# A change to a kernel

A Trainium2 kernel in raw Bass. Each change is traced through the code before it is run; then its result is given, and at the end why.

## The inputs

From the reference program:

~~~python
D_MODEL = 1024
BATCH = 1
SEQ = 1024
DEPTH = 1
CTX_LEN = 256
GRID_W = 64
D_MIX = D_MODEL
HEAD_DIM = 64
D_ATTN = D_MIX // 2
N_Q_HEADS = D_ATTN // HEAD_DIM
N_KV_HEADS = 2
Q_PER_KV = N_Q_HEADS // N_KV_HEADS
D_KV = N_KV_HEADS * HEAD_DIM
D_LRU = D_MIX - D_ATTN
LRU_BLOCKS = 8
LRU_BLOCK = D_LRU // LRU_BLOCKS
CONV_W = 4
CONV_PAD_LEFT = 2
RG_C = 8.0
ROPE_THETA = 10000.0
ROPE_FREQS = HEAD_DIM // 4
Q_BLOCK = 128
D_IN = D_ATTN + 2 * D_KV + 2 * D_LRU
PEER_HEADS = 8
PEER_NKEYS = 128
PEER_N = PEER_NKEYS * PEER_NKEYS
PEER_DKEY = 256
PEER_TOPK = 16
PEER_CHUNK = 128
N_MOD = 6
EPS = 1e-6
kernel_name = "hybrid_rglru_gqa_peer_prefix_dit"
_drawn_inputs = setup_inputs
def setup_inputs(seed: int = 0) -> dict:
    key = jax.random.key(seed)
    ks = jax.random.split(key, 26)
    f32 = jnp.float32
    def nrm(k, shape, scale):
        return jax.random.normal(k, shape, f32) * scale
    def gain(k, n):
        return 1.0 + 0.02 * jax.random.normal(k, (DEPTH, n), f32)
    a0 = jax.random.uniform(ks[25], (DEPTH, 2, D_LRU), f32, 0.9, 0.999)
    rg_lambda = jnp.log(a0) - jnp.log1p(-a0)
    return {
        "x": nrm(ks[0], (BATCH, SEQ, D_MODEL), 1.0),
        "c": nrm(ks[1], (BATCH, D_MODEL), 1.0),
        "ctx": nrm(ks[2], (BATCH, CTX_LEN, D_MODEL), 1.0),
        "c_ctx": nrm(ks[3], (D_MODEL,), 1.0),
        "w_mod": nrm(ks[4], (DEPTH, D_MODEL, N_MOD * D_MODEL), 0.5 * D_MODEL ** -0.5),
        "b_mod": nrm(ks[5], (DEPTH, N_MOD * D_MODEL), 0.01),
        "g_pre_mix": gain(ks[6], D_MODEL),
        "g_post_mix": gain(ks[7], D_MODEL),
        "g_pre_ffn": gain(ks[8], D_MODEL),
        "g_post_ffn": gain(ks[9], D_MODEL),
        "w_in": nrm(ks[10], (DEPTH, D_MODEL, D_IN), D_MODEL ** -0.5),
        "q_norm_g": gain(ks[11], HEAD_DIM),
        "k_norm_g": gain(ks[12], HEAD_DIM),
        "conv_w": nrm(ks[13], (DEPTH, CONV_W, D_LRU), CONV_W ** -0.5),
        "conv_b": nrm(ks[14], (DEPTH, D_LRU), 0.01),
        "rg_wa": nrm(ks[15], (DEPTH, 2, LRU_BLOCKS, LRU_BLOCK, LRU_BLOCK), LRU_BLOCK ** -0.5),
        "rg_ba": nrm(ks[16], (DEPTH, 2, D_LRU), 0.01),
        "rg_wi": nrm(ks[17], (DEPTH, 2, LRU_BLOCKS, LRU_BLOCK, LRU_BLOCK), LRU_BLOCK ** -0.5),
        "rg_bi": nrm(ks[18], (DEPTH, 2, D_LRU), 0.01),
        "rg_lambda": rg_lambda,
        "w_out": nrm(ks[19], (DEPTH, D_MIX, D_MODEL), D_MIX ** -0.5),
        "peer_wq": nrm(ks[20], (DEPTH, D_MODEL, PEER_HEADS * PEER_DKEY), D_MODEL ** -0.5),
        "peer_subkeys": nrm(ks[21], (DEPTH, PEER_HEADS, 2, PEER_NKEYS, PEER_DKEY // 2), (PEER_DKEY // 2) ** -0.5),
        "peer_u": nrm(ks[22], (DEPTH, PEER_N, D_MODEL), D_MODEL ** -0.5),
        "peer_v": nrm(ks[23], (DEPTH, PEER_N, D_MODEL), D_MODEL ** -0.5),
    }
def setup_inputs(seed=0):
    import zlib
    import numpy as np
    out = dict(_drawn_inputs(seed))
    spreads = {}
    factors = {'g_post_ffn': 8.0, 'q_norm_g': 8.0, 'k_norm_g': 8.0, 'rg_ba': 8.0, 'rg_bi': 6.926}
    for name, (base, spread) in spreads.items():
        noise = np.random.default_rng([zlib.crc32(name.encode()), seed]).standard_normal(out[name].shape)
        drawn = base * np.exp(spread * noise) if base else spread * noise
        out[name] = __import__('jax').numpy.asarray(drawn.astype(out[name].dtype))
    for name, factor in factors.items():
        out[name] = (out[name] * factor).astype(out[name].dtype)
    return out
~~~

## The kernel

This version passes the check below. Parts that the changes do not touch are left out, as marked.

~~~python
from contextlib import ExitStack
import numpy as np
import concourse.bass as bass
from concourse import mybir
ALU = mybir.AluOpType
ACT = mybir.ActivationFunctionType
AX = mybir.AxisListType.X
F32 = mybir.dt.float32
U32 = mybir.dt.uint32
P = 128
D = 1024
KT = D // P
# ... lines 13 to 15 left out
NTOK = NX + NC_
HD = 64
NQ, NKV = 8, 2
D_ATTN = NQ * HD
D_KV = NKV * HD
# ... lines 21 to 29 left out
KEYS = CTX + SEQ
# ... lines 31 to 43 left out
ATT_T = 3 * NQ
# ... lines 45 to 51 left out
OUT_AT, ROWS_AT, HXT_AT, Q_AT = 35, 43, 46, 48
# ... lines 53 to 60 left out
QZ_ROW = 2 * 512 + 2 * HD
# ... lines 62 to 69 left out
    def link(self, ins):
        self.step(ins)
        self.sync()
# ... lines 73 to 75 left out
def layer(nc, t):
    with ExitStack() as ctx:
# ... lines 78 to 81 left out
        ident = sb("ident", [P, P])
# ... lines 83 to 98 left out
        small = sb("small", [P, 64])
# ... lines 100 to 124 left out
        cosr = view(NTOK * HD, NTOK, HD)
        sinr = view(NTOK * HD, NTOK, HD)
        junk = view(D)
        at[0] = max(at[0], lru_at + 5 * LW + 1)
        tabs = view(4 * NTOK * HD, 4, NTOK, HD)
        gq = view(2 * HD, 2, HD)
# ... lines 131 to 169 left out
        pr = view(KEYS)
        pT = view(KEYS, NTOK, P)
        qc = view(4 * P, 4, P)
        lc = view(4 * P, 4, P)
        att = view(4 * P, 4, P)
        at[0] = 0
        wo = view(KT * D, KT, D)
# ... lines 177 to 182 left out
        q_half, z_half = xm_new[:, 0:512], xm_new[:, 512:1024]
        late_q = wo[:, 0:4, :].rearrange("p a b -> p (a b)").rearrange("p (t n) -> p t n", t=KT)
        late_z = wo[:, 4:8, :].rearrange("p a b -> p (a b)").rearrange("p (t n) -> p t n", t=KT)
        mix = pr[:, 0:D]
        sq = pT.rearrange("p t n -> p (t n)")[:, 0:D]
        hxT = view(KT * P, KT, P)
        sel = view(SELS * QP, SELS, QP)
        hot = view(2 * QP)
        wT = view(P)
        idxf = view(P)
        ff = hxT.rearrange("p t n -> p (t n)")
        h_in = [hxT, xm_next.rearrange("p (t n) -> p t n", t=KT)]
# ... lines 195 to 200 stand in the diff
        pairs = cand[:, 0:2 * PAIRS].rearrange("p (h n) -> p h n", h=2)
        pabu = cand[:, 0:P].bitcast(U32).rearrange("p (a h k) -> p a h k", a=2, h=4)
        pab = cand[:, 0:P].rearrange("p (a h k) -> p a h k", a=2, h=4)
        selv = cand[:, P:2 * P].rearrange("p (a h k) -> p a h k", a=2, h=4)
        q_tok = pr[:, 0:D]
        q_T = pT[:, 0:8, :]
        oneh = mix.rearrange("p (h k a) -> p h k a", h=4, k=TOPK)
        ixu = sb("ixu", [P, PH, 2, TOPK], U32)
        posu = sb("posu", [P, PH, TOPK], U32)
        idx_u = sb("idx_u", [P, SLOTS], U32)
        idx_v = [view(P).bitcast(U32) for _ in range(2)]
        assert at[0] <= ATT_AT
        psum = ctx.enter_context(nc.psum_tensor("psum", [P, 8 * 512], F32))
        def bank(b, n=1):
            return psum[:, 512 * b:512 * (b + n)]
        hx_cur = bank(6, 2)
        ffn = bank(4, 2)
        wT_ps = bank(4)[:, 0:P]
        idxT_ps = bank(2)[:, 0:P]
        def kv_bank(m):
            return bank(5 if m % 2 else 4).rearrange("p (t c) -> p t c", t=2)
# ... lines 222 to 228 stand in the diff
            if isinstance(c, int) and c == 0:
                return j
            return SLOTS + LEAD + 3 * RUN * (j // (2 * RUN)) + j % (2 * RUN) - STRIDE
        def v_place(c, j):
            if j < LEAD or isinstance(c, int) and c == NX - 1:
                return SLOTS + j
            if j < SLOTS - TAIL:
                return SLOTS + LEAD + 3 * RUN * ((j - LEAD) // RUN) + 2 * RUN + (j - LEAD) % RUN
            return SLOTS + LEAD + MIXED + j - (SLOTS - TAIL)
        def landed(eng, c, place):
            r = slot(c, place)
            eng.wait_ge(got[r], 16 * ((c * STRIDE + place) // RING + 1))
# ... lines 241 to 246 left out
        S = {n: sem(n) for n in (
            "filled", "passed", "w_qz_loaded", "norm_sq", "norm_var", "norm_sd", "h_stored0", "h_stored1", "raw_q_ready", "raw_z_ready", "raw_q_out", "raw_z_out", "lam_ready", "mod_cols", "vec_chain", "act_chain", "pool_chain", "c_loaded",
            "gains_loaded", "wm_loaded0", "wm_loaded1", "wm_loaded2", "wm_loaded3", "wm_used",
            "acc_loaded", "staged_in0", "staged_in1", "mod_summed", "mod_rows", "mod_out",
            "silu_ready", "tanh_c", "g1_ready", "a2_ready", "b2_ready", "g2_ready",
            "modT_ready", "kvl_loaded", "x_loaded", "x_sq",
            "x_var", "x_sd", "xn_ready", "xT_first", "xT_ready", "hT_vec", "hT_act", "kv_ready", "lru_ready",
            "l_out", "k_sq", "k_var", "k_sd", "krot_ready", "kT_ready",
            "aq_sq", "aq_var", "aq_sd", "aq_rot", "aq_turned", "aq_moved",
            "dstaged0", "dstaged1", "dstaged2", "dmod_used", "tabs_made", "tab_stored",
            "h_in0", "h_in1",
            "q_half_stored", "z_half_stored",
            "hx_moved", "qz_loaded",
            "ff_free", "s_used", "k_staged", "tab_loaded", "lruw_loaded", "bd_loaded",
# ... lines 261 to 268 stand in the diff
            "u_used", "v_used",
            "gelu_in", "gelu_tanh", "w_ready", "wT_ready", "sel_ready", "ffn_sq", "ffn_var",
            "ffn_sd", "ffn_out",  "out_ready", "out_stored")}
        got = [sem(f"got{r}") for r in range(RING)]
        block = ctx.enter_context(nc.Block())
        def wait(eng, name, val):
            if isinstance(val, int) and val <= 0:
                return
            eng.wait_ge(S[name], val)
        @block.sync
        def _(sp):
            for i, name in enumerate(("c", "c_ctx")):
# ... lines 281 to 296 left out
            for i, name in enumerate(("q_norm_g", "k_norm_g")):
                sp.dma_start(gq[:, i, :], t[name].broadcast_to([P, HD])).then_inc(S["tab_loaded"], 16)
# ... lines 299 to 318 left out
            def load_bd():
                sp.wait_ge(S["filled"], 4)
                for d in range(2):
                    for g, w in enumerate(("rg_wa", "rg_wi")):
# ... lines 323 to 338 left out
            for a in range(2):
                sp.dma_start(qz_scr[:, :, D + HD * a:D + HD * a + HD].rearrange("c p d -> p c d"),
# ... lines 341 to 362 left out
            def load_wo(kt, loaded):
                if kt < 4:
                    for kv in range(NKV):
                        o = (kv * NQ // NKV + kt) * HD
                        sp.dma_start(wo[64 * kv:64 * kv + 64, kt, :], t["w_out"][o:o + HD]).then_inc(S[loaded], 16)
                else:
                    sp.dma_start(wo[:, kt, :], t["w_out"][kt * P:kt * P + P]).then_inc(S[loaded], 16)
# ... lines 370 to 386 left out
            def load_l(n):
                sp.wait_ge(S["out_half"], 2 * n)
                sp.dma_start(lc, l_scr[:, :, n * P:n * P + P].rearrange("f p c -> p f c")).then_inc(S["l_loaded"], 16)
# ... lines 390 to 396 left out
            def load_x(n):
                wait(sp, "xm_moved", n)
                sp.dma_start(xm_new, t["xin"][n + NC_])\
                    .then_inc(S["xc_loaded"], 16)
# ... lines 401 to 410 left out
            sp.wait_ge(S["out_half"], 2)
# ... lines 412 to 445 left out
        def _(pool):
            ch = Chain(pool, S["pool_chain"])
            ch.link(nc.gpsimd.memset(ident[:, :], 0.0))
            ch.link(nc.gpsimd.affine_select(out=ident[:, :], in_=ident[:, :], compare_op=ALU.not_equal, fill=1.0,
# ... lines 450 to 544 left out
        def _(act):
# ... lines 546 to 548 left out
            A(csil, ccol, ACT.Tanh, scale=0.5).then_inc(S["tanh_c"], 1)
# ... lines 550 to 555 left out
            def x_mod(m, latent):
# ... lines 557 to 560 left out
                for kt in range(KT):
                    ins = A(tokens(m)[:, kt, P:2 * P], psum[:, D + kt * P:D + (kt + 1) * P], ACT.Identity,
                            scale=modc[:, sc_, kt:kt + 1], bias=modc[:, sh_, kt:kt + 1])
                ins.then_inc(S["hT_act"], 1)
            def k_square(m):
                act.wait_ge(S["kv_ready"], m + 1)
                wait(act, "krot_ready", m)
# ... lines 568 to 571 left out
            def move_l(m):
                for f in range(LF):
                    act.wait_ge(S["lru_ready"], LF * m + f + 1)
                    dst = XL[:, f, m * 256 + PADL + GAP:m * 256 + PADL + GAP + 256] if m else XL[:, f, PADL:PADL + CTX]
                    A(dst, bank(6 + f % 2)[:, 0:256], ACT.Copy).then_inc(S["l_out"], 1)
            def pair(m):
# ... lines 578 to 588 left out
                if m == 1:
                    act.wait_ge(S["aq_turned"], 1)
                    A(qc, bank(4).rearrange("p (j c) -> p j c", j=4), ACT.Copy).then_inc(S["aq_moved"], 1)
                    act.wait_ge(S["raw_z_ready"], 1)
                    A(Z0, bank(6).rearrange("p (f c) -> p f c", f=LF), ACT.Copy).then_inc(S["raw_z_out"], 1)
                    act.wait_ge(S["raw_z_out"], 1)
                    A(zt, Z0, ACT.Square, scale=GELU_C ** 0.5).then_inc(S["z_sq"], 1)
                if m == 2:
                    act.wait_ge(S["z_in"], 1)
                    A(zt, zt, ACT.Tanh, scale=GELU_K).then_inc(S["z_tanh"], 1)
# ... lines 599 to 609 left out
            def gate_r(k):
                d = k % 2
                act.wait_ge(S["gates_r"], k + 1)
                wait(act, "lru_m", k - 1)
                A(tr[d], psum[:, 0:LW], ACT.Tanh, scale=0.5, bias=lrub[:, d, 0, k // 2:k // 2 + 1])\
                    .then_inc(S["r_out"], 1)
            def gate_a(k):
                d = k % 2
                wait(act, "lru_free", k - 1)
                act.wait_ge(S["r_out"], k + 1)
                ch.link(A(av[d], tr[d], ACT.Exp, scale=kcol(k), bias=kcol(k)))
                A(bv[d], av[d], ACT.Square)
                A(tr[d], tr[d], ACT.Tanh, scale=kcol(k), bias=kcol(k)).then_inc(S["lru_a"], 1)
            def gate_i(k):
                d = k % 2
                act.wait_ge(S["gates_i"], k + 1)
                A(ti[d], psum[:, 0:LW], ACT.Tanh, scale=0.5, bias=lrub[:, d, 1, k // 2:k // 2 + 1])\
# ... lines 627 to 633 left out
            A(lt[:, 1, :], lt[:, 0, :], ACT.Exp, scale=-1.0).then_inc(S["lam_exp"], 1)
            for m in range(1, NTOK // 2 - 1):
                pair(m)
            last_pair(NTOK // 2 - 1)
            def lru_clamp(f):
                for d in range(2):
                    act.wait_ge(S["lru_m"], 2 * f + d + 1)
                    ch.step(A(bv[d], bv[d], ACT.Relu, scale=-1.0))
            def lru_roots():
                ch.sync()
                for d in range(2):
                    A(bv[d], bv[d], ACT.Sqrt, scale=0.25).then_inc(S["lru_s"], 1)
            def probs(n, h):
                a, b = 44 + h % 2, 46 + h % 2
                act.wait_ge(S["negmax_ready"], n * NQ + h + 1)
# ... lines 649 to 654 stand in the diff
                    act.wait_ge(S["qz_loaded"], 16 * n)
                else:
                    act.wait_ge(S["raw_q_out"], 1)
                    act.wait_ge(S["raw_z_out"], 2)
                A(q_sq, raw_q, ACT.Square).then_inc(S["aq_sq"], 1)
                A(z_sq, raw_z, ACT.Square, scale=GELU_C ** 0.5).then_inc(S["z_sq"], 1)
            def shape_raw(n):
                act.wait_ge(S["z_in"], n + 1)
                A(z_sq, z_sq, ACT.Tanh, scale=GELU_K).then_inc(S["z_tanh"], 1)
                act.wait_ge(S["aq_var"], n + 1)
                A(small[:, 16:24], small[:, 16:24], ACT.Sqrt).then_inc(S["aq_sd"], 1)
            def move_raw(n):
                act.wait_ge(S["aq_turned"], n + 1)
                A(qc, bank(3).rearrange("p (j c) -> p j c", j=4), ACT.Copy).then_inc(S["aq_moved"], 1)
            def move_late(c):
                act.wait_ge(S["raw_q_ready"], c + 1)
                if c > 1:
                    act.wait_ge(S["xm_moved"], 1)
                if c > 2:
                    act.wait_ge(S["q_half_stored"], 16 * (c - 2))
                A(raw_q if c == 1 else q_half, bank(4), ACT.Copy).then_inc(S["raw_q_out"], 1)
                act.wait_ge(S["raw_z_ready"], c + 1)
                if c > 2:
                    act.wait_ge(S["z_half_stored"], 16 * (c - 2))
                A(qz[:, 512:1024] if c == 1 else z_half, bank(5), ACT.Copy).then_inc(S["raw_z_out"], 1)
            def attention(n, cols, behind):
                probs(n, 0)
                for h in range(NQ):
                    for g in range(3):
# ... lines 684 to 698 stand in the diff
                act.wait_ge(S["out_half"], 2 * n + 2)
                A(sq, psum[:, 0:D], ACT.Square, accum_out=small[:, 48:49]).then_inc(S["norm_sq"], 1)
                if n:
                    A(mix, psum[:, 0:D], ACT.Copy)
                act.wait_ge(S["norm_var"], 2 * n + 1)
                A(small[:, 49:50], small[:, 49:50], ACT.Sqrt).then_inc(S["norm_sd"], 1)
                cols(ROWS_AT)
                act.wait_ge(S["xm_ready"], n + 1)
                A(sq, xm_new, ACT.Square, accum_out=small[:, 48:49]).then_inc(S["norm_sq"], 1)
                act.wait_ge(S["norm_var"], 2 * n + 2)
                A(small[:, 49:50], small[:, 49:50], ACT.Sqrt).then_inc(S["norm_sd"], 1)
                cols(HXT_AT)
# ... lines 711 to 714 left out
                if n == 0:
                    act.wait_ge(S["hxT_ready"], 1)
                    A(hxT[:, 0:4, :], bank(2).rearrange("p (t n) -> p t n", t=4), ACT.Copy)\
                        .then_inc(S["hxT_out"], 1)
                    act.wait_ge(S["hxT_ready"], 2)
                    A(hxT[:, 4:KT, :], bank(3).rearrange("p (t n) -> p t n", t=4), ACT.Copy)\
                        .then_inc(S["hxT_out"], 1)
                else:
                    A(hxT, bank(2, 2).rearrange("p (t n) -> p t n", t=KT), ACT.Copy).then_inc(S["hxT_out"], 1)
                def move_q(i):
                    cols(Q_AT + 3 * i + 3)
                    act.wait_ge(S["q_ready"], 4 * n + i + 1)
                    A(q_tok[:, 512 * (i % 2):512 * (i % 2) + 512], bank(i), ACT.Copy).then_inc(S["q_out"], 1)
                def move_qT(u):
# ... lines 729 to 732 left out
                    A(q_T, bank(2 * u, 2).rearrange("p (t n) -> p t n", t=8), ACT.Copy).then_inc(S["qT_out"], 1)
                if n == 0:
                    for i in range(4):
                        move_q(i)
                        act.wait_ge(S["qT_ready"], i + 1)
                        A(q_T[:, 4 * (i % 2):4 * (i % 2) + 4, :], bank(i).rearrange("p (t n) -> p t n", t=4),
                          ACT.Copy).then_inc(S["qT_out"], 1)
# ... lines 740 to 746 left out
            def move_weights(c):
                act.wait_ge(S["wT_ready"], c + 1)
                ch.link(A(wT, wT_ps, ACT.Copy))
            def columns(c, lo, hi):
                for j in range(lo, hi):
                    i, n = j // QUADS, QP * (j % QUADS) + j // QUADS
                    act.wait_ge(S["v_used"], c * SLOTS + j + 1 - SELS) if j >= SELS else None
                    A(sel[:, j % SELS, :], hot[:, QP - 1 - i:2 * QP - 1 - i], ACT.Copy, scale=wT[:, n:n + 1])\
# ... lines 755 to 758 left out
            def move_sum(c):
                act.wait_ge(S["v_used"], (c + 1) * SLOTS)
                act.wait_ge(S["ff_free"], c + 1)
                A(ff, ffn, ACT.Copy).then_inc(S["ffn_out"], 1)
# ... lines 763 to 769 left out
            def gelu(c):
                act.wait_ge(S["gelu_in"], c + 1)
                A(gx, gx, ACT.Tanh, scale=GELU_K).then_inc(S["gelu_tanh"], 1)
# ... lines 773 to 781 left out
            def lead_columns(c, lo):
                if c + 2 < NX:
                    columns(c, lo, RAW_AT)
                    open_raw(c + 2)
                    columns(c, RAW_AT, SHAPE_AT)
                    shape_raw(c + 2)
                    columns(c, SHAPE_AT, LEAD)
                    move_raw(c + 2)
                else:
                    columns(c, lo, LEAD)
            def none(b):
                pass
# ... lines 794 to 804 stand in the diff
            act.wait_ge(S["kT_ready"], NTOK // 2)
            gate_a(1)
            gate_i(1)
            act.wait_ge(S["mod_out"], 1)
            probs(0, 0)
            for f in range(LF - 1):
                a = 2 * f
                lru_clamp(f)
                if f:
                    move_pv(a - 1)
                lru_roots()
                gate_r(a + 2)
# ... lines 817 to 829 left out
            move_pv(NQ - 3)
            lru_roots()
            for h in (NQ - 2, NQ - 1):
                for g in range(3):
                    move_pT(h, g)
                if h + 1 < NQ:
                    probs(0, h + 1)
                else:
                    act.wait_ge(S["g1_ready"], 1)
                    A(ff, bank(2, 2), ACT.Copy).then_inc(S["g1_moved"], 1)
# ... lines 840 to 878 left out
        def _(dve):
# ... lines 880 to 887 left out
            def x_norm(m):
# ... lines 889 to 893 left out
                ch.link(V.reciprocal(small[:, 4:6], small[:, 2:4]))
# ... lines 895 to 906 left out
            def key_norm(m):
# ... lines 908 to 910 left out
                ch.link(V.tensor_reduce(small[:, 16:20], kswp.rearrange("p (h d) -> p h d", d=HD), AX, ALU.add))
                ch.link(V.tensor_scalar(small[:, 16:20], small[:, 16:20], 1.0 / HD, EPS, ALU.mult, ALU.add))
                dve.sem_inc(S["k_var"], 1)
            def key_rope(m):
                kv = kv_bank(m)
                dve.wait_ge(S["k_sd"], m + 1)
                ch.link(V.reciprocal(small[:, 32:36], small[:, 16:20]))
                for t_ in range(2):
                    ch.step(V.tensor_tensor(
                        kk.rearrange("p (h t d) -> p t h d", h=2, t=2)[:, t_],
                        kv[:, t_, 0:D_KV].rearrange("p (h d) -> p h d", h=2),
                        small[:, 32 + 2 * t_:34 + 2 * t_].unsqueeze(2).broadcast_to([P, 2, HD]), ALU.mult))
                ch.sync()
                wait(dve, "kT_ready", m)
# ... lines 925 to 933 left out
                ch.link(V.tensor_tensor(k3, k3, cos_.unsqueeze(1).broadcast_to([P, 2, 2 * HD]), ALU.mult))
# ... lines 935 to 938 left out
            def query_norm(n, sq, at_):
                dve.wait_ge(S["aq_sq"], n + 1)
                ch.link(V.tensor_reduce(small[:, at_:at_ + NQ], sq.rearrange("p (h d) -> p h d", d=HD), AX, ALU.add))
                ch.link(V.tensor_scalar(small[:, at_:at_ + NQ], small[:, at_:at_ + NQ], 1.0 / HD, EPS,
                                        ALU.mult, ALU.add))
                dve.sem_inc(S["aq_var"], 1)
            def query_rope(n, raw, at_, cos_, sin_, qk_, swp, rot):
                dve.wait_ge(S["aq_sd"], n + 1)
                ch.link(V.reciprocal(small[:, at_ + 16:at_ + 24], small[:, at_:at_ + NQ]))
                heads = "p (h d) -> p h d"
                ch.link(V.tensor_tensor(
                    qk_.rearrange(heads, d=HD), raw.rearrange(heads, d=HD),
                    small[:, at_ + 16:at_ + 24].unsqueeze(2).broadcast_to([P, NQ, HD]), ALU.mult))
                def half_of(ap, which):
                    return ap.rearrange("p (h x s f) -> p h x s f", x=2, s=2, f=16)[:, :, :, which, :]
                for hf_ in range(2):
                    tb = sin_.rearrange("p (x s f) -> p x s f", x=2, s=2)[:, :, hf_, :]
                    ch.step(V.tensor_tensor(half_of(swp, hf_), half_of(qk_, 1 - hf_),
                                            tb.unsqueeze(1).broadcast_to([P, NQ, 2, 16]), ALU.mult))
                ch.sync()
                q3 = qk_.rearrange(heads, d=HD)
                ch.link(V.tensor_tensor(q3, q3, cos_.unsqueeze(1).broadcast_to([P, NQ, HD]), ALU.mult))
# ... lines 961 to 1013 left out
            def shape_raw(n):
# ... lines 1015 to 1018 left out
                dve.wait_ge(S["l_loaded"], 16 * n)
# ... lines 1020 to 1040 left out
            for i in range(2):
                scale, shift = (modc[:, 2 * i + o, :].rearrange("p (g j) -> p g j", g=2) for o in range(2))
                ch.step(V.scalar_tensor_tensor(scale, cols[:, i, 2:4, :], 1.0,
# ... lines 1044 to 1049 left out
            for i in range(2):
                g = gq[:, i, :]
                ch.step(V.tensor_tensor(tabs[:, 2 * i], cosr, g.unsqueeze(1).broadcast_to([P, NTOK, HD]), ALU.mult))
# ... lines 1053 to 1069 left out
            ch.link(V.reciprocal(lt[:, 2, :], lt[:, 2, :]))
# ... lines 1071 to 1105 left out
                y, g = hf(f)[:, lx], Z0[:, f, :]
                if f == LF - 1:
                    ch.link(V.tensor_tensor(lc[:, f, :], y[:, 0:P], hb[:, CTX + GAP:CTX + GAP + P], ALU.add))
                    ch.link(V.scalar_tensor_tensor(lc[:, f, :], lc[:, f, :], 0.5, g, ALU.mult, ALU.mult))
                    dve.sem_inc(S["lc_first"], 1)
                ch.link(V.tensor_tensor(y, y, hb[:, lx], ALU.add))
                if f < LF - 1:
                    ch.link(V.scalar_tensor_tensor(lc[:, f, :], y[:, 0:P], 0.5, g, ALU.mult, ALU.mult))
                    dve.sem_inc(S["lc_first"], 1)
                dve.sem_inc(S["lru_out"], 1)
            def negmax(n, h):
                a = 44 + h % 2
                dve.wait_ge(S["scores_ready"], n * NQ + h + 1)
# ... lines 1119 to 1136 stand in the diff
            def variance(count, at_, sq, var):
                dve.wait_ge(S[sq], count)
                V.tensor_scalar(small[:, at_ + 1:at_ + 2], small[:, at_:at_ + 1], 1.0 / D, EPS,
                                ALU.mult, ALU.add).then_inc(S[var], 1)
            def rstd(count, at_, sd):
                dve.wait_ge(S[sd], count)
                ch.link(V.reciprocal(small[:, at_ + 2:at_ + 3], small[:, at_ + 1:at_ + 2]))
            def top16(lists):
                passed = S["passed"]
                def each(op, alone=True):
                    for vals, idx, src, scratch in lists:
                        ch.step(op(vals, idx, src, scratch))
                    if alone:
# ... lines 1150 to 1156 left out
            def retrieve(n, u, between):
                if n:
                    dve.wait_ge(S["s_ready"], 2 * n + u + 1)
                for j in range(2):
# ... lines 1161 to 1176 left out
                    top16([(top[:, TOPK * (h + i):TOPK * (h + i + 1)], posu[:, h + i, :], pairs[:, i, :],
# ... lines 1178 to 1205 left out
            def route(n, between):
                retrieve(n, 0, between)
                retrieve(n, 1, lambda: None)
                t3 = top.rearrange("p (h k) -> p h k", k=TOPK)
# ... lines 1210 to 1212 left out
            def post_first():
# ... lines 1214 to 1217 left out
                dve.wait_ge(S["xc_loaded"], 16)
# ... lines 1219 to 1231 left out
            def post(n, fill, mix_at, xm_at):
                fill(mix_at)
                variance(2 * n + 1, 48, "norm_sq", "norm_var")
                fill(mix_at + 2)
# ... lines 1236 to 1238 left out
                dve.wait_ge(S["xc_loaded"], 16 * n + 16)
                ch.link(V.tensor_tensor(xm_new, xm_new, mix, ALU.add))
                dve.sem_inc(S["xm_ready"], 1)
                fill(xm_at)
                variance(2 * n + 2, 48, "norm_sq", "norm_var")
                fill(xm_at + 2)
# ... lines 1245 to 1250 left out
            def gates(n):
# ... lines 1252 to 1254 left out
                ch.link(V.reciprocal(small[:, 56:64], small[:, 56:64]))
# ... lines 1256 to 1284 left out
            def filler(c):
                done = [0]
                def fill(upto):
                    hi = min(upto, SLOTS)
                    u_slots(c, done[0], hi)
                    done[0] = max(done[0], hi)
                return fill
            def none(j):
                pass
            negmax(0, 0)
            dve.wait_ge(S["mod_rows"], 1)
            dve.wait_ge(S["gains_loaded"], 48)
            V.scalar_tensor_tensor(rows[:, :], bank(6, 2), one_a2[:, 0:1], rows[:, :], ALU.add, ALU.mult)\
                .then_inc(S["mod_out"], 1)
# ... lines 1299 to 1305 stand in the diff
                    lru_scan(a)
# ... lines 1307 to 1317 stand in the diff
                    negmax(0, a + 2)
                    lru_in(a + 3)
            post_first()
            take_hx()
            copy(xm_cur, xm_new)
            dve.sem_inc(S["xm_moved"], 1)
            route(0, lambda: None)
            open_raw(1)
            fill = filler(0)
            fill(2)
            gates(0)
            shape_raw(1)
            fill(4)
            turn_indices(0)
            attention(1, fill, IN_FIRST)
            post(1, fill, MIX_FIRST, XM_FIRST)
            fill(SLOTS)
# ... lines 1335 to 1342 left out
            for k in range(NX - 2):
                fill = filler(k + 1)
                fill(2)
                gates(k + 1)
                attention(k + 2, fill, IN_LOOP)
                post(k + 2, fill, MIX_AT, XM_AT)
                fill(SLOTS)
# ... lines 1350 to 1369 left out
        def _(pe):
            M = nc.tensor.matmul
            T = nc.tensor.transpose
            pe.wait_ge(S["filled"], 2)
            def x_transpose(m):
                pe.wait_ge(S["xn_ready"], m + 1)
                for tt in range(2):
                    for kt in range(KT):
                        ins = T(psum[:, tt * D + kt * P:tt * D + (kt + 1) * P], xp[:, tt, kt * P:(kt + 1) * P],
                                ident[:, :])
                    ins.then_inc(S["xT_ready" if tt else "xT_first"], 1)
            def gate(k, g):
# ... lines 1382 to 1386 left out
                else:
                    wait(pe, "i_out", k)
                for o in range(0, LW, 512):
                    w = min(512, LW - o)
                    ins = M(psum[:, o:o + w], lhsT=bd[:, (2 * d + g) * LF + f, :], rhs=cu(f)[:, o:o + w],
                            start=True, stop=True)
                ins.then_inc(S["gates_i" if g else "gates_r"], 1)
            def mod_sum():
                pe.wait_ge(S["mod_summed"], 1)
                pe.wait_ge(S["dmod_used"], 4 * DSTAGE)
                for i in range(2):
                    for g, b in ((G1, 0), (B2, 2), (A2, 4), (G2, 6)):
                        ins = M(bank(6 + i)[g:g + QP, :], lhsT=ones[:, 0:QP], rhs=acc[:, b + i, :],
                                start=True, stop=True)
                ins.then_inc(S["mod_rows"], 1)
            def keys(m, tt):
                if tt:
                    pe.wait_ge(S["hT_act"], m + 1)
                else:
                    pe.wait_ge(S["hT_vec"], m + 1)
                    wait(pe, "k_staged", m - 1)
                    if m == 2:
                        pe.wait_ge(S["aq_moved"], 1)
                for kt in range(KT):
                    ins = M(kv_bank(m)[:, tt, :], lhsT=tokens(m)[:, kt, tt * P:tt * P + P],
# ... lines 1412 to 1414 left out
            def first_q():
                pe.wait_ge(S["w_qz_loaded"], 32)
                pe.wait_ge(S["k_staged"], 1)
                for kt in range(KT):
                    ins = M(bank(4), lhsT=tokens(1)[:, kt, 0:P], rhs=w_q[:, kt, :],
                            start=(kt == 0), stop=(kt == KT - 1))
                ins.then_inc(S["raw_q_ready"], 1)
            def turn_q(n, rot, b):
                pe.wait_ge(S["aq_rot"], n + 1)
                for j in range(4):
                    ins = T(bank(b)[:, j * P:(j + 1) * P], rot[:, j * P:(j + 1) * P], ident[:, :])
                ins.then_inc(S["aq_turned"], 1)
            def first_z():
                pe.wait_ge(S["l_out"], 2 * LF - 1)
                for f in range(LF):
                    for kt in range(KT):
                        ins = M(bank(6)[:, f * P:f * P + P], lhsT=w_z[:, kt, f * P:f * P + P],
                                rhs=tokens(1)[:, kt, 0:P], start=(kt == 0), stop=(kt == KT - 1))
                ins.then_inc(S["raw_z_ready"], 1)
            def recurrent(m, f):
                pe.wait_ge(S["hT_vec"], m + 1)
                pe.wait_ge(S["hT_act"], m + 1)
                wait(pe, "l_out", LF * m + f - 1)
# ... lines 1438 to 1440 left out
                for kt in range(KT):
                    ins = M(bank(6 + f % 2)[:, 0:256], lhsT=w_kvl[:, kt, o:o + P], rhs=tokens(m)[:, kt, :],
                            start=(kt == 0), stop=(kt == KT - 1))
                ins.then_inc(S["lru_ready"], 1)
            def turn_keys(m):
                pe.wait_ge(S["krot_ready"], m + 1)
                for tt in range(2):
                    ins = T(kv_bank(m)[:, 0, tt * P:tt * P + P], krot[:, tt * P:tt * P + P], ident[:, :])
# ... lines 1449 to 1474 left out
            for g in range(4):
                M(bank(4)[QP * g:QP * g + QP, :], lhsT=ones[0:1, 0:QP], rhs=bmod[0:1, 512 * g:512 * g + 512],
                  start=True, stop=False)
            for kt in range(KT):
# ... lines 1479 to 1482 left out
                for g in range(4):
                    ins = M(bank(4)[QP * g:QP * g + QP, :], lhsT=sil32[:, kt, :],
                            rhs=wm(kt)[:, 512 * g:512 * g + 512], start=False, stop=(kt == KT - 1))
            ins.then_inc(S["wm_used"], 1)
            pe.wait_ge(S["mod_cols"], 1)
            for j in range(4):
                ins = T(bank(6)[:, j * P:(j + 1) * P], rowm[:, j * P:(j + 1) * P], ident[:, :])
            ins.then_inc(S["modT_ready"], 1)
            pe.wait_ge(S["kvl_loaded"], 16)
            pe.wait_ge(S["mod_cols"], 2)
            for m in range(NTOK // 2 - 1):
                pair(m)
            last_pair(NTOK // 2 - 1)
# ... lines 1496 to 1515 stand in the diff
                if kt == 0:
                    pe.wait_ge(S["i_out"], 2 * LF)
                    pe.wait_ge(S["wo_first"], 16 * 7)
# ... lines 1519 to 1525 stand in the diff
                    ins = M(bank(i), lhsT=att[:, kt, :] if kt < 4 else lc[:, kt - 4, :],
                            rhs=wo[:, kt, 512 * i:512 * i + 512], start=(kt == 0), stop=(kt == 3))
                    if kt == 3:
                        ins.then_inc(S["out_half"], 1)
            def scores(n, h):
                if h == 0:
                    pe.wait_ge(S["aq_moved"], n + 1)
                    wait(pe, "idxT_copied", n)
                wait(pe, "probs_ready", n * NQ + h)
                o, at_ = 64 * (h % 2), score_at(n)
                for b in range(0, KEYS, 512):
                    w = min(512, KEYS - b)
                    ins = M(psum[:, at_ + b:at_ + b + w], lhsT=qc[o:o + 64, h // 2, :], rhs=kT[o:o + 64, b:b + w],
                            start=True, stop=True)
                ins.then_inc(S["scores_ready"], 1)
            def attention(n, fill, behind):
                scores(n, 0)
                for h in range(NQ):
# ... lines 1544 to 1551 stand in the diff
                        wait(pe, "pt_out", n * ATT_T + l)
# ... lines 1553 to 1567 stand in the diff
            def late_raw(c):
                b = c % 2
                if c == 1:
                    pe.wait_ge(S["w_qz_loaded"], 64)
                pe.wait_ge(S["h_in%d" % b], 16 * ((c + 1) // 2))
                wait(pe, "raw_q_out", c - 1)
                for kt in range(KT):
                    ins = M(bank(4), lhsT=h_in[b][:, kt, :], rhs=late_q[:, kt, :], start=(kt == 0), stop=(kt == KT - 1))
                ins.then_inc(S["raw_q_ready"], 1)
                pe.wait_ge(S["raw_z_out"], c)
                for f in range(LF):
                    for kt in range(KT):
                        ins = M(bank(5)[:, f * P:f * P + P], lhsT=late_z[:, kt, f * P:f * P + P], rhs=h_in[b][:, kt, :],
                                start=(kt == 0), stop=(kt == KT - 1))
                ins.then_inc(S["raw_z_ready"], 1)
            def spread(b, r, ready):
                for i in range(2):
                    ins = M(bank(b + i), lhsT=ident[r:r + 1, r:r + 1].broadcast_to([1, P]),
                            rhs=rows[r:r + 1, 512 * i:512 * i + 512], start=True, stop=True)
# ... lines 1587 to 1608 stand in the diff
                    spread(2, G1, "g1_ready")
                    fill(ROWS_AT)
                    pe.wait_ge(S["xm_ready"], n + 1)
                    spread(2, A2, "a2_ready")
                    spread(0, B2, "b2_ready")
                else:
                    spread(4, A2, "a2_ready")
                    spread(6, B2, "b2_ready")
                fill(HXT_AT)
                for kt in range(KT):
                    if n == 0 and kt == 0:
                        pe.wait_ge(S["hx_ready"], 1)
                    elif kt == 0 or n == 0 and kt == 4:
# ... lines 1622 to 1624 left out
                    ins = T(psum[:, 1024 + kt * P:1024 + (kt + 1) * P], hx_new[:, kt * P:(kt + 1) * P], ident[:, :])
                ins.then_inc(S["hxT_ready"], 1)
                fill(Q_AT)
# ... lines 1628 to 1632 left out
                def q(i):
                    for kt in range(KT):
                        fill(Q_AT + 3 * i + kt // 3)
                        if n == 0 and i == 0 and kt == 4:
                            pe.wait_ge(S["hxT_out"], 2)
                        ins = M(bank(i), lhsT=hxT[:, kt, :], rhs=wq[:, kt, 512 * i:512 * i + 512],
                                start=(kt == 0), stop=(kt == KT - 1))
                    ins.then_inc(S["q_ready"], 1)
                def turn_keyed(u):
                    fill(QT_AT[u])
                    pe.wait_ge(S["q_out"], 4 * n + 2 * u + 2)
                    for j in range(8):
                        ins = T(bank(2 * u + j // 4)[:, (j % 4) * P:(j % 4 + 1) * P], q_tok[:, j * P:(j + 1) * P],
                                ident[:, :])
                    ins.then_inc(S["qT_ready"], 1)
                def compare(u):
                    fill(S_AT[u])
                    pe.wait_ge(S["qT_out"], 2 * n + u + 3)
                    for j in range(8):
                        ins = M(similar(u, j), lhsT=q_T[:, j, :], rhs=skT[:, 8 * u + j, :], start=True, stop=True)
                    ins.then_inc(S["s_ready"], 1)
                def turn_first(i):
                    pe.wait_ge(S["q_out"], i + 1)
                    for j in range(4):
                        ins = T(bank(i)[:, j * P:(j + 1) * P], q_tok[:, (4 * (i % 2) + j) * P:(4 * (i % 2) + j + 1) * P],
                                ident[:, :])
                    ins.then_inc(S["qT_ready"], 1)
                def compare_first(i):
                    pe.wait_ge(S["qT_out"], i + 1)
                    for j in range(4):
                        ins = M(bank(i)[:, j * NK:(j + 1) * NK], lhsT=q_T[:, 4 * (i % 2) + j, :],
# ... lines 1664 to 1680 left out
            def turn_weights(c):
                wait(pe, "ffn_out", c)
                pe.wait_ge(S["w_ready"], c + 1)
                T(wT_ps, wt, ident[:, :]).then_inc(S["wT_ready"], 1)
            def turn_indices(n):
                pe.wait_ge(S["idx_ready"], 2 * n + 2)
                T(idxT_ps, idxf, ident[:, :]).then_inc(S["idxT_ready"], 1)
            def v_slots(c, lo, hi):
                for j in range(lo, hi):
# ... lines 1690 to 1692 left out
                    for b in range(2):
                        ins = M(bank(4 + b)[QP * q:QP * q + QP, :], lhsT=sel[:, j % SELS, :],
# ... lines 1695 to 1705 left out
            for s in range(2 * LF):
                if s == NQ - 2:
                    out_first(0)
# ... lines 1709 to 1712 left out
                if s == NQ - 2:
                    out_first(4)
                    out_first(5)
# ... lines 1716 to 1718 left out
                if s == NQ - 1:
                    pe.wait_ge(S["probs_ready"], NQ)
                    spread(2, G1, "g1_ready")
                    out_first(6)
                values(s)
                if s == NQ - 2:
                    out_first(1)
# ... lines 1726 to 1747 left out
            for k in range(NX - 2):
                done = [LEAD]
                def fill(b):
                    hi = min(LEAD + b // RUN * RUN, SLOTS)
                    v_slots(k, done[0], hi)
                    done[0] = max(done[0], hi)
                attention(k + 2, fill, none)
                post(k + 2, fill)
                fill(SLOTS)
# ... lines 1757 to 1771 left out
def _rope_tables():
    f = np.float32
    nf = HD // 4
# ... lines 1775 to 1778 left out
    cos = np.stack([cos, cos], 2).reshape(SEQ, HD)
    sin = np.stack([-sin, sin], 2).reshape(SEQ, HD)
    cos = np.concatenate([np.ones((CTX, HD), f), cos])
    sin = np.concatenate([np.zeros((CTX, HD), f), sin])
    return [np.ascontiguousarray(a.reshape(NTOK, P, HD).transpose(1, 0, 2).astype(f)) for a in (cos, sin)]
# ... lines 1784 to 1812 left out
~~~

## The check

Each version is built for the chip and then run in the instruction-level simulator with its race detector on. The run must end, and the outputs must be finite and agree with the reference within bounds. A version can fail by a data race, a semaphore race, a deadlock, NaN or inf, wrong values, a read of memory that it has not written, or a refusal by the build. The simulator fills memory that was never written with NaN and refuses most reads of bytes that still belong to an earlier tile.

## Change 1, to the kernel above

~~~diff
--- before.py
+++ after.py
@@ -195,6 +195,7 @@
         q_sq, q_rot = pr[:, 0:512], pr[:, 512:1024]
         z_sq = pT[:, 0:LF, :]
         act_, gx, wt, gate, top = (view(SLOTS) for _ in range(5))
+        tok = top
         cand = pT[:, 8:10, :].rearrange("p t n -> p (t n)")
         cnd2 = att
         tv = pr[:, D:D + 4 * TOPK].rearrange("p (i a k) -> p i a k", i=2, a=2)
@@ -222,7 +223,11 @@
         def score_at(n):
             return 512 * 3 if isinstance(n, int) and n == 0 else 0
         def first_pv(h):
-            return bank(6 + h % 2)[0:64, 2 * P:3 * P]
+            return bank(6 + h % 2)[:, 2 * P:2 * P + HD]
+        def pair_at(n, i):
+            if n == 0:
+                return bank(7 if i == 3 else 6)[:, 3 * P:4 * P]
+            return bank(3)[:, 2 * P:3 * P]
         def similar(u, i):
             return bank(2 * u + i // 4)[:, (i % 4) * NK:(i % 4 + 1) * NK]
         def u_place(c, j):
@@ -261,8 +266,8 @@
             "conv_done", "gates_r", "gates_i", "r_out", "i_out", "lru_a", "lru_m", "lru_i", "lru_s",
             "lru_free", "lru_out", "lc_first", "lru_stored0", "lru_stored1", "z_sq", "z_tanh", "z_in", "z_done", "lam_exp",
             "wq_loaded", "wo_first", "wo_loaded", "g1_moved",
-            "l_loaded", "xc_loaded", "scores_ready", "negmax_ready", "probs_ready", "probs_normed",
-            "pt_ready", "pt_out", "pv_ready", "att_ready", "out_half",
+            "l_loaded", "xc_loaded", "scores_ready", "negmax_ready", "probs_ready", "sum_inverted",
+            "pt_ready", "pt_out", "pv_ready", "tok_ready", "pair_turned", "att_ready", "out_half",
             "xm_ready", "hx_ready", "hxT_ready", "hxT_out", "q_ready",
             "q_out", "qT_ready", "qT_out", "s_first", "s_ready",  "gate_in", "gate_exp",
             "idx_ready", "xm_moved", "idxT_ready", "idxT_copied", "hot_made",
@@ -649,6 +654,14 @@
                 wait(act, "pt_ready", n * ATT_T + 3 * h)
                 A(pr, psum[:, score_at(n):score_at(n) + KEYS], ACT.Exp, scale=HD ** -0.5, bias=small[:, a:a + 1],
                   accum_out=small[:, b:b + 1]).then_inc(S["probs_ready"], 1)
+            def move_tok(n, h, pv):
+                o, b = HD * (h % 2), 46 + h % 2
+                act.wait_ge(S["sum_inverted"], n * NQ + h + 1)
+                A(tok[:, o:o + HD], pv, ACT.Copy, scale=small[:, b:b + 1]).then_inc(S["tok_ready"], 1)
+            def move_pair(n, i):
+                if i == 3:
+                    act.wait_ge(S["pair_turned"], n + 1)
+                A(att[:, i, :], pair_at(n, i), ACT.Copy).then_inc(S["att_ready"], 1)
             def open_raw(n):
                 act.wait_ge(S["idx_ready"], 2 * n)
                 if n > 1:
@@ -684,15 +697,18 @@
                         l, k = 3 * h + g, 4 if g < 2 else 2
                         cols(HEAD_EVERY * h + FIRST_T + g)
                         act.wait_ge(S["pt_ready"], n * ATT_T + l + 1)
+                        if g == 2 and h % 2 == 0 and h:
+                            move_pair(n, h // 2 - 1)
                         A(pT[:, 4 * g:4 * g + k, :], bank(3)[:, 0:k * P], ACT.Copy).then_inc(S["pt_out"], 1)
                     if h + 1 < NQ:
                         probs(n, h + 1)
                     cols(HEAD_EVERY * h + FIRST_T + 3)
                     act.wait_ge(S["pv_ready"], n * NQ + h + 1)
-                    o = 64 * (h % 2)
-                    A(att[o:o + 64, h // 2, :], bank(3)[0:64, 0:P], ACT.Copy).then_inc(S["att_ready"], 1)
+                    move_tok(n, h, bank(3)[:, 0:HD])
                     behind(h)
             def post(n, cols):
+                if n:
+                    move_pair(n, 3)
                 cols(OUT_AT + 6)
                 if n == 0:
                     A(small[:, 43:44], one_a2[:, 0:1], ACT.Sqrt)
@@ -794,11 +810,14 @@
             def move_pT(h, g):
                 l, k = 3 * h + g, 4 if g < 2 else 2
                 act.wait_ge(S["pt_ready"], l + 1)
+                if g == 2 and h % 2 == 0 and h:
+                    move_pair(0, h // 2 - 1)
                 A(pT[:, 4 * g:4 * g + k, :], bank(6 + l % 2)[:, 0:k * P], ACT.Copy).then_inc(S["pt_out"], 1)
             def move_pv(h):
-                o = 64 * (h % 2)
                 act.wait_ge(S["pv_ready"], h + 1)
-                A(att[o:o + 64, h // 2, :], first_pv(h), ACT.Copy).then_inc(S["att_ready"], 1)
+                move_tok(0, h, first_pv(h))
+                if h == NQ - 1:
+                    move_pair(0, 3)
             act.wait_ge(S["krot_ready"], NTOK // 2)
             act.wait_ge(S["tab_stored"], 32)
             gate_r(1)
@@ -1119,18 +1138,17 @@
                 ch.link(V.tensor_reduce(small[:, a:a + 1], psum[:, score_at(n):score_at(n) + KEYS], AX, ALU.max))
                 V.tensor_scalar(small[:, a:a + 1], small[:, a:a + 1], -HD ** -0.5, None, ALU.mult)\
                     .then_inc(S["negmax_ready"], 1)
-            def normalise(n, h):
+            def invert_sum(n, h):
                 b = 46 + h % 2
                 dve.wait_ge(S["probs_ready"], n * NQ + h + 1)
-                ch.link(V.reciprocal(small[:, b:b + 1], small[:, b:b + 1]))
-                V.tensor_scalar(pr, pr, small[:, b:b + 1], None, ALU.mult).then_inc(S["probs_normed"], 1)
+                V.reciprocal(small[:, b:b + 1], small[:, b:b + 1]).then_inc(S["sum_inverted"], 1)
             def attention(n, fill, at):
                 first_max, first_norm, next_max, every = at
                 fill(first_max)
                 negmax(n, 0)
                 for h in range(NQ):
                     fill(first_norm + every * h)
-                    normalise(n, h)
+                    invert_sum(n, h)
                     if h + 1 < NQ:
                         fill(next_max + every * h)
                         negmax(n, h + 1)
@@ -1299,7 +1317,7 @@
             lru_in(1)
             for f in range(LF):
                 a = 2 * f
-                normalise(0, a)
+                invert_sum(0, a)
                 if f + 2 < LF:
                     conv(f + 2)
                 if f + 1 < LF:
@@ -1307,11 +1325,11 @@
                     negmax(0, a + 1)
                     lru_scan(a + 1)
                     lru_in(a + 2)
-                    normalise(0, a + 1)
+                    invert_sum(0, a + 1)
                 else:
                     negmax(0, a + 1)
                     lru_scan(a)
-                    normalise(0, a + 1)
+                    invert_sum(0, a + 1)
                     lru_scan(a + 1)
                 join(f)
                 if f + 1 < LF:
@@ -1496,20 +1514,26 @@
             def turn_probs(h, g):
                 l = 3 * h + g
                 if g == 0:
-                    pe.wait_ge(S["probs_normed"], h + 1)
+                    pe.wait_ge(S["probs_ready"], h + 1)
                     if h == 0:
                         pe.wait_ge(S["mod_out"], 1)
                 else:
-                    wait(pe, "att_ready", h)
+                    wait(pe, "tok_ready", h)
+                    wait(pe, "att_ready", (h - 1) // 2)
                 wait(pe, "pt_out", l - 1)
                 for j in range(4 if g < 2 else 2):
                     kt = 4 * g + j
                     ins = T(bank(6 + l % 2)[:, j * P:(j + 1) * P], pr[:, kt * P:(kt + 1) * P], ident[:, :])
+                if g == 2 and h % 2 == 0 and h:
+                    ins = turn_pair(0, h // 2 - 1)
                 ins.then_inc(S["pt_ready"], 1)
+            def turn_pair(n, i):
+                pe.wait_ge(S["tok_ready"], n * NQ + 2 * i + 2)
+                return T(pair_at(n, i), tok, ident[:, :])
             def values(h):
                 pe.wait_ge(S["pt_out"], 3 * h + 3)
                 for kt in range(NTOK):
-                    ins = M(first_pv(h), lhsT=v[:, kt, 64 * (h % 2):64 * (h % 2) + 64], rhs=pT[:, kt, :],
+                    ins = M(first_pv(h), lhsT=pT[:, kt, :], rhs=v[:, kt, 64 * (h % 2):64 * (h % 2) + 64],
                             start=(kt == 0), stop=(kt == NTOK - 1))
                 ins.then_inc(S["pv_ready"], 1)
             def out_first(kt):
@@ -1519,7 +1543,7 @@
                 elif kt in (2, 3, 7):
                     pe.wait_ge(S["wo_loaded"], 16 * 5)
                 if kt < 4:
-                    pe.wait_ge(S["att_ready"], 2 * kt + 2)
+                    pe.wait_ge(S["att_ready"], kt + 1)
                 else:
                     pe.wait_ge(S["lc_first"], kt - 3)
                 for i in range(2):
@@ -1544,8 +1568,10 @@
                     fill(HEAD_EVERY * h + FIRST_T)
                     if h + 1 < NQ:
                         scores(n, h + 1)
-                    pe.wait_ge(S["probs_normed"], n * NQ + h + 1)
-                    pe.wait_ge(S["att_ready"], n * NQ + h)
+                    pe.wait_ge(S["probs_ready"], n * NQ + h + 1)
+                    pe.wait_ge(S["tok_ready"], n * NQ + h)
+                    if h:
+                        wait(pe, "att_ready", 4 * n + (h - 1) // 2)
                     for g in range(3):
                         fill(HEAD_EVERY * h + FIRST_T + g)
                         l = 3 * h + g
@@ -1553,15 +1579,17 @@
                         for j in range(4 if g < 2 else 2):
                             kt = 4 * g + j
                             ins = T(bank(3)[:, j * P:(j + 1) * P], pr[:, kt * P:(kt + 1) * P], ident[:, :])
+                        if g == 2 and h % 2 == 0 and h:
+                            ins = turn_pair(n, h // 2 - 1)
                         ins.then_inc(S["pt_ready"], 1)
                     fill(HEAD_EVERY * h + FIRST_T + 3)
-                    pv = bank(3)[0:64, 0:P]
+                    pv = bank(3)[:, 0:HD]
                     for kt in range(NTOK):
                         if kt == 8:
                             pe.wait_ge(S["pt_out"], n * ATT_T + 3 * h + kt // 4 + 1)
                         elif kt == 0:
                             pe.wait_ge(S["pt_out"], n * ATT_T + 3 * h + 3)
-                        ins = M(pv, lhsT=v[:, kt, 64 * (h % 2):64 * (h % 2) + 64], rhs=pT[:, kt, :],
+                        ins = M(pv, lhsT=pT[:, kt, :], rhs=v[:, kt, 64 * (h % 2):64 * (h % 2) + 64],
                                 start=(kt == 0), stop=(kt == NTOK - 1))
                     ins.then_inc(S["pv_ready"], 1)
                     behind(h)
@@ -1587,22 +1615,27 @@
                 ins.then_inc(S[ready], 1)
             def post(n, fill):
                 fill(OUT_AT)
-                pe.wait_ge(S["att_ready"], n * NQ + NQ)
                 if n:
+                    turn_pair(n, 3).then_inc(S["pair_turned"], 1)
+                    pe.wait_ge(S["att_ready"], 4 * n + 3)
                     pe.wait_ge(S["wo_loaded"], 16 * 17)
                 else:
                     pe.wait_ge(S["wo_loaded"], 16 * 5)
                 def out(i, kt):
                     return M(bank(i), lhsT=att[:, kt, :] if kt < 4 else lc[:, kt - 4, :],
-                             rhs=wo[:, kt, 512 * i:512 * i + 512], start=(kt == 0), stop=(kt == KT - 1))
+                             rhs=wo[:, kt, 512 * i:512 * i + 512], start=(kt == 0), stop=(kt == 3))
                 if n == 0:
-                    for kt in (2, 7, 3):
-                        out_first(kt)
+                    out_first(2)
+                    turn_pair(0, 3).then_inc(S["pair_turned"], 1)
+                    out_first(7)
+                    out_first(3)
                 else:
                     pe.wait_ge(S["z_done"], n)
                     for i in range(2):
-                        for kt in range(KT):
-                            fill(OUT_AT + 3 * i + kt // 3)
+                        for j, kt in enumerate((0, 1, 2, 4, 5, 6, 7, 3)):
+                            fill(OUT_AT + 3 * i + j // 3)
+                            if kt == 3:
+                                pe.wait_ge(S["att_ready"], 4 * n + 4)
                             ins = out(i, kt)
                         ins.then_inc(S["out_half"], 1)
                 if n:
~~~

### Trace

1. Hunks in order.
- `tok = top`: alias, shape [P, SLOTS].
- `first_pv` becomes bank 6+h%2, all partitions, columns 256:320. New `pair_at`: for n=0 bank 6 (bank 7 for i=3), columns 384:512; otherwise bank 3, columns 256:384.
- Semaphores: `probs_normed` replaced by `sum_inverted`; `tok_ready` and `pair_turned` added.
- ACT `move_tok` copies pv, scaled by `small[:, 46+h%2]`, into `tok`; `move_pair` copies `pair_at` into `att[:, i, :]`.
- ACT `attention`, `post`, `move_pT`, `move_pv` call them.
- DVE `normalise` becomes `invert_sum`, a reciprocal only.
- PE `turn_probs` waits changed, `turn_pair` added, `values` operands swapped, `out_first` count kt+1.
- PE `attention` likewise; `post` reorders kt and sets `stop=(kt == 3)`.

2. Shapes. `M(first_pv(h), lhsT=pT[:, kt, :], rhs=v[:, kt, 64-wide])` gives [128 queries, 64], matching `first_pv`. `T(pair_at, tok, ident)` needs `tok` of 128 columns; SLOTS is left out, though `wt`, one of the `view(SLOTS)`, with `T(wT_ps, wt, ...)` into 128 partitions gives SLOTS=128. The transpose puts head 2i on partitions 0:64 and head 2i+1 on 64:128, the old `att` layout. ACT Copy with a pointer scale already appears in `columns`. All operands are legal.

3. Column `b = 46 + h % 2`. Writers: `probs` through `accum_out`, then `V.reciprocal` in place after `probs_ready`. Reader: `move_tok` after `sum_inverted >= n*NQ+h+1`. Is `probs(h+2)`, which rewrites column b, ordered after `move_tok(h)` reads it? In the loop ACT issues probs(h+1), move_tok(h), three pT copies, probs(h+2). `probs(h+2)` waits `pt_ready >= 3(h+2)`, the g=2 transposes of head h+1, and PE waited `tok_ready >= n*NQ+h+1` before those, which closes it. For n=0 the `else` branch at g=1 and g=2 of head h+1 has `wait(pe, "tok_ready", h+1)`, the same chain.

4. `pr`. The removed DVE write took `probs_normed` with it. PE now waits `probs_ready`, the completion of the Exp. The next Exp waits `pt_ready >= 3h`. At g=2 with even h above 0 the increment sits on `turn_pair`, a later transpose; the Trainium skill, "TensorE: Matmul & The Clock Gate", states that a transpose is a matmul and matmuls complete in program order. `pr` stays covered.

5. `att_ready` counts, n≥1. Four increments per block: pair 0 at h=2, pair 1 at h=4, pair 2 at h=6, pair 3 in `post`. PE at h=3 waits 4n+1, at h=5 4n+2, at h=7 4n+3; at h=1 and 2 it waits 4n, the previous block's total. Pair i is issued during head 2i+2, ahead of these waits. `turn_pair(n, 0)` at h=2 waits `tok_ready >= 8n+2`, already waited at the head's start. In `post`, `turn_pair(n, 3)` waits 8n+8, ACT waits `pair_turned >= n+1`, PE waits 4n+4 before kt=3. No cycle forms.

6. Bank 3 at n≥1, h=2, g=2. PE writes columns 0:256 and 256:384, then increments `pt_ready`. ACT waits it, runs `move_pair`, then the pT copy with `pt_out`. PE's pv group (`start` at kt 0, columns 0:64) waits `pt_out >= 3h+3`, not `att_ready`. Can the pv write collide with the `move_pair` read? The Trainium skill, "PSUM — Partial Sum Buffer", gives ScalarE a strict FIFO queue and warns that a bank collides even at disjoint columns; it does not state ACT completion order. The read in `move_pair` is issued in full ahead of the copy that signals, and the bytes are disjoint. Columns 256:384 are rewritten first at h=3, g=0, behind `att_ready >= 4n+1`. A small risk of a bank report remains here.

7. The pv group itself: `pt_out >= 3h+3` precedes kt 0, so no transpose enters bank 3 between kt 0 and 9. `move_tok` reads behind `pv_ready`; the next transposes wait `tok_ready >= 8n+h+1`. Clean.

8. `tok` overwrite. `turn_pair(n, 0)` at h=2, g=2 reads heads 0 and 1. `move_tok(2)` overwrites columns 0:64 behind `pv_ready` of head 2, a later matmul. `move_tok(1)` was complete by the `tok_ready` wait. For pair 3, the next writer of `top` is `top16` in `retrieve`, behind `s_ready`, later PE work.

9. The alias with `top`. `route(n)` writes `top` and forms `t3`; `gates(n)` follows. DVE order: `route(0)`, `open_raw(1)`, `fill(2)`, `gates(0)`, `shape_raw(1)`, `attention(1)`. Can `move_tok(1, 0)` overwrite `top` before its last reader? `move_tok` waits `sum_inverted >= 9`, issued by DVE after `gates(0)`, whose `ch.link` steps sync. In the loop `gates(k + 1)` likewise precedes `attention(k + 2)`. An ACT reader tied to `gate_in`/`gate_exp` would finish before `gates` proceeds. The readers of `t3` are in lines left out; the printed order puts `gates` first. Whether `view(SLOTS)` also overlays the earlier LRU region during n=0 is open; `lru_at` and the offsets are left out, so that overlap cannot be formed.

10. n=0 banks. l=3h+g selects bank 6+l%2. h=2: l=6,7,8 use banks 6,7,6; at g=2 columns 0:256, the pair at bank 6 columns 384:512, `first_pv(2)` bank 6 columns 256:320: disjoint. Bank 6 is next transposed at h=3, g=1 (l=10), behind `tok_ready >= 3` and `att_ready >= 1`. h=3, g=0 (l=9) goes to bank 7 behind `pt_out >= 8`; `first_pv(1)` in bank 7 was moved before `turn_pair(0, 0)` passed `tok_ready >= 2`. h=2, g=0 writes bank 6 behind only `pt_out >= 5`; `first_pv(0)` there was covered by `tok_ready >= 1` at h=1, g=1. Pair 3 uses bank 7 columns 384:512 behind `tok_ready >= 8`, after `first_pv(7)` is read.

11. n=0 deadlock. `tok_ready` counts mirror the old `att_ready` counts per head, with `sum_inverted >= h+1` added; the old flow needed `probs_normed` from the same DVE point earlier. `out_first(0)` at s=6 needs pair 0, issued at h=2. `out_first(1)` after `values(6)` needs pair 1, from h=4. `out_first(2)` needs pair 2, from h=6. `move_pv(7)` gives `tok_ready` 8, then waits `pair_turned >= 1`; PE reaches it after `out_first(2)`, whose `wo_loaded` wait stood there before. `out_first(3)` waits 4. Total after block 0 is 4, agreeing with 4n. The call of `move_pv(7)` lies in lines left out.

12. Out-projection at n≥1: order 0,1,2,4,5,6,7,3, start on kt 0, stop on kt 3, the last; `out_half` on the last matmul. `turn_pair(n, 3)` in bank 3 is read before `spread(2, G1)` writes banks 2 and 3, since PE waited 4n+4. `move_pair` writing `att` (alias `cnd2`) comes later than the old writes did.

13. Numerics. Unnormalised probabilities lie in [0, 1] after max subtraction, the sum is at least 1, and scaling moves after the matmul in fp32. Equivalent within rounding.

14. Weighing. No printed line yields a certain fault. Possible ones, in order: an overlay of `tok` on LRU buffers at n=0, a bank report at step 6, an unseen reader of `top`. The riskiest new access is the `move_tok` write into `top`, closed by `act.wait_ge(S["sum_inverted"], n * NQ + h + 1)` after `gates`. The forecast is a pass.

Verdict before the run: it passes the check (chance of passing: 66 in 100).

### Result

The version passed the check. It also gave the right result on a Trainium2 chip.

## Why change 1 passed

A near version failed with a data race:

~~~text
PsumBankConflict: PSUM bank conflict (core 0): Activation READ(psum) and the earlier PE WRITE(psum) both use PSUM bank 6, partitions 0-31, and nothing orders them: the earlier instruction is PE instruction #512 and engine Activation is only synchronized with PE instructions through #511.
Prior Instruction I-18737 :  PE Matmult wait:S[tok_ready]>=2 out=[dt.float32@psum_set+3456:[[4096, 128], [1, 128]]] in=[dt.float32@ident_set:[[128, 128], [1, 128]], dt.float32@arena_set+25792:[[30272, 128], [1, 128]]] start_tensor_calc=True stop_tensor_calc=True is_transpose=True tile_size=(128, 128) tile_position=(0, 0)  update:S[pair_turned]++1
[cut]
~~~

From that version to this one (the hunks that bear on the fault; 4 others are left out):

~~~diff
--- before.py
+++ after.py
@@ -810,7 +811,7 @@
                 l, k = 3 * h + g, 4 if g < 2 else 2
                 act.wait_ge(S["pt_ready"], l + 1)
-                A(pT[:, 4 * g:4 * g + k, :], bank(6 + l % 2)[:, 0:k * P], ACT.Copy).then_inc(S["pt_out"], 1)
                 if g == 2 and h % 2 == 0 and h:
                     move_pair(0, h // 2 - 1)
+                A(pT[:, 4 * g:4 * g + k, :], bank(6 + l % 2)[:, 0:k * P], ACT.Copy).then_inc(S["pt_out"], 1)
             def move_pv(h):
                 act.wait_ge(S["pv_ready"], h + 1)
@@ -1524,10 +1525,10 @@
                     kt = 4 * g + j
                     ins = T(bank(6 + l % 2)[:, j * P:(j + 1) * P], pr[:, kt * P:(kt + 1) * P], ident[:, :])
+                if g == 2 and h % 2 == 0 and h:
+                    ins = turn_pair(0, h // 2 - 1)
                 ins.then_inc(S["pt_ready"], 1)
-                if g == 2 and h % 2 == 0 and h:
-                    turn_pair(0, h // 2 - 1)
             def turn_pair(n, i):
                 pe.wait_ge(S["tok_ready"], n * NQ + 2 * i + 2)
-                T(pair_at(n, i), tok, ident[:, :]).then_inc(S["pair_turned"], 1)
+                return T(pair_at(n, i), tok, ident[:, :])
             def values(h):
                 pe.wait_ge(S["pt_out"], 3 * h + 3)
@@ -1579,7 +1580,7 @@
                             kt = 4 * g + j
                             ins = T(bank(3)[:, j * P:(j + 1) * P], pr[:, kt * P:(kt + 1) * P], ident[:, :])
+                        if g == 2 and h % 2 == 0 and h:
+                            ins = turn_pair(n, h // 2 - 1)
                         ins.then_inc(S["pt_ready"], 1)
-                    if h % 2 == 0 and h:
-                        turn_pair(n, h // 2 - 1)
                     fill(HEAD_EVERY * h + FIRST_T + 3)
                     pv = bank(3)[:, 0:HD]
~~~

The weak place is bank 6 at n=0, h=2, g=2 (l=8). PE transposes `pr` into columns 0:256, then `tok` into `pair_at(0, 0)`, columns 384:512, and ACT copies columns 0:256 behind `pt_ready`. The rule comes from the Trainium skill, "PSUM — Partial Sum Buffer", and the message agrees: two engines on one bank and quadrant must be ordered, even at disjoint columns.

`ins = turn_pair(0, h // 2 - 1)` ahead of `ins.then_inc(S["pt_ready"], 1)` keeps it right. The increment rides on the pair transpose, and matmuls complete in program order, so one wait covers all three writes.

The near version incremented `pt_ready` first and issued the pair transpose afterwards. I-18737 is that transpose: it waits `tok_ready>=2` and writes offset 3456 = 6·512 + 384. ACT was synchronized through #511, and the write is #512. The reader is cut from the message; it is likely the `pT` copy in `move_pT`. By the same page such an overlap raises `PSUM_COLLISION` on a chip and can give wrong reads (not run). The loop for n≥1 had the same order in bank 3 (not run).

`move_pair` is also issued before the copy that increments `pt_out`, which `values` waits on before writing `first_pv(2)` in bank 6; the opposite order was not reached.

The trace in hindsight. The forecast was right. Steps 4 and 6 hold the deciding fact, `pt_ready` on `turn_pair`, but use it only for `pr` and bank 3. Step 10 closes bank 6 with "disjoint", which orders nothing; that increment does. Step 14 ranks the `top` alias riskiest instead.

False in step 10: "behind only `pt_out >= 5`"; g=0 also waits `probs_ready >= 3`. Step 8's "behind `s_ready`" is printed only for n≥1: that wait in `retrieve` stands under `if n:`, and the wait for n=0 is left out.

Steps 2, 9 and 11 rested on left-out lines (SLOTS, readers of `t3`, LRU offsets, `move_pv(7)`). The message shows `tok` read as 128 columns. The check reported neither step 6's bank risk nor the possible overlay, and the chip gave the right result; ACT completion order stays unstated.

To carry over. When a matmul or transpose is added into spare columns of a PSUM bank that another engine reads, check that the reader's semaphore is incremented by the last PE write to that bank or by a later matmul or transpose, or that PE waits for the reader before the added write, and that the added read is covered before PE's next write there. Disjoint columns do not order two engines on one bank and quadrant.
